# Two-layer modulated block: attention, mLSTM, convolution and pooling branches, convolutional FFN

A Trainium2 kernel in Tile, and a series of changes to it. Each change is traced through the code, then its result is given.

The kernel runs two layers over 512 main rows and 256 context rows, keeping the normalised input as high and low parts in `UH` and `UL` so that `PE` can multiply split operands. Python generators for attention, gates, modulation, mLSTM heads and branch merges are interleaved by `run`, which steps each at its own rate until all are exhausted. Most buffers are fixed-address tensors that `Pool` cuts out of one `slab` through `Arena`, so a later tensor often takes an earlier one's bytes. `mod_dve` sums weighted `w_mod` rows on `DVE`, folds partitions with a matmul, and `mod_finish` delivers each channel to `mods` or `gdram`. Engines and DMAs are ordered by semaphores that are generated from overlapping reads and writes in the order the code issues them.

## The inputs

The reference program's inputs, by name, type and shape:

~~~text
x: float32 [1, 512, 1024]
c: float32 [1, 1024]
ctx: float32 [1, 256, 1024]
c_ctx: float32 [1024]
w_mod: float32 [2, 1024, 6144]
b_mod: float32 [2, 6144]
norm_g: float32 [2, 4, 1024]
w_in: float32 [2, 1024, 8976]
mlstm_qk_conv: float32 [2, 3, 1024]
mlstm_gate_bias: float32 [2, 4, 4]
pool_w: float32 [2, 4, 128, 128]
pool_scale: float32 [2, 512]
attn_sink: float32 [2, 8]
sconv_w: float32 [2, 3, 512]
w_branch: float32 [2, 4, 512, 1024]
w_out: float32 [2, 1024, 1024]
ffn_up: float32 [2, 1024, 5632]
ffn_conv: float32 [2, 3, 5632]
ffn_down: float32 [2, 2816, 1024]
~~~

## The kernel

This version passes the check below. Parts that the changes do not touch are left out, as marked.

~~~python
import math
from itertools import cycle
from contextlib import ExitStack
import concourse.bass as bass
import concourse.tile as tile
from concourse import mybir
from concourse.bass import ds, ts
from concourse._compat import with_exitstack
F32 = mybir.dt.float32
F32R = mybir.dt.float32r
AF = mybir.ActivationFunctionType
ALU = mybir.AluOpType
AX = mybir.AxisListType
PSUM = bass.MemoryType.PSUM
P = 128
ARENA = 121 * 256
RATE_GATES = (1, 1.2)
RATE_MOD = 0.1
RATE_MID = 0.55
FIRST_GATES = (9, 18)
GATE_STOPS = (8, 16)
KV_CUT = (512, 256)
EDGES = ((0, 3, 6, 9, 12, 15, 17, 22), (0, 4, 8, 12, 15, 18, 22))
DOWN_ROWS = (5, 4)
DOWN_AHEAD = (2, 1)
D = 1024
KC = 8
TX = 512
TC = 256
T = 768
NT = 6
HM = 4
DFF = 2816
NF = DFF // P
EPS = 1e-6
O_Q, O_K, O_V, O_O, O_G, O_P = 0, 512, 1024, 1536, 2048, 2064
O_AQ, O_AK, O_AV = 2576, 3088, 3216
# ... lines 38 to 67 left out
):
    nc = tc.nc
    PE, ACT, DVE, POOL = nc.tensor, nc.scalar, nc.vector, nc.gpsimd
    uid = [0]
    def nm(s):
        uid[0] += 1
        return f"{s}_{uid[0]}"
    def pool(name, side):
        return tc.alloc_tile_pool(name=nm(name), bufs=1, side=side)
    def t(p, shape, tag, dt=F32, bufs=1):
        return p.tile(shape, dt, tag=tag, name=nm(tag), bufs=bufs)
    class Arena:
        def __init__(self, base, words):
            self.base = base
            self.free = [[0, words, 0]]
            self.clock = 0
        def take(self, n, top=False):
            n = (n + 7) // 8 * 8
            if top:
# ... lines 87 to 91 left out
                return off, n
            best = None
            runs, i = [], 0
            while i < len(self.free):
                k = i
                while k + 1 < len(self.free) and self.free[k][0] + self.free[k][1] == self.free[k + 1][0]:
                    k += 1
                runs.append((i, k, sum(f[1] for f in self.free[i : k + 1])))
                i = k + 1
            for i0, k0, run in runs:
                for i in range(i0, k0 + 1):
                    size, age = 0, 0
                    for k in range(i, k0 + 1):
                        size += self.free[k][1]
                        age = max(age, self.free[k][2])
                        if size >= n:
                            inside = self.free[i][0] > self.free[i0][0]
                            key = (inside, run > n, run, age)
                            if best is None or key < best[0]:
                                best = (key, i, k)
                            break
            if best is None:
                raise MemoryError(f"arena: {n} of {sum(f[1] for f in self.free)} words")
            _, i, k = best
# ... lines 116 to 120 left out
        def give(self, off, n):
            self.clock += 1
            self.free.append([off, n, self.clock])
            self.free.sort()
    class Pool:
        def __init__(self, top=False):
            self.tags = {}
            self.top = top
        def tile(self, shape, dt, tag, name=None, bufs=1):
            n = math.prod(shape[1:])
            slots = self.tags.setdefault(tag, [])
            if len(slots) < bufs:
                s = arena.take(n, self.top)
            else:
                s = slots.pop(0)
                assert s[1] >= n, tag
            slots.append(s)
            return at(name, shape, dt, arena.base + 4 * s[0])
        def place(self, tag):
            return arena.base + 4 * self.tags[tag][-1][0]
        def release(self, *tags):
            for tg in tags or list(self.tags):
                for s in self.tags.pop(tg):
                    arena.give(*s)
    class Scratch:
        def __init__(self, **places):
            self.places = places
            self.last = {}
        def tile(self, shape, dt, tag, name=None, bufs=1):
            if tag in self.places:
                self.last[tag] = self.places[tag].pop(0)
                self.places[tag].append(self.last[tag])
            else:
                self.last[tag] = slot("raw")
            return at(name, shape, dt, self.last[tag])
        def place(self, tag):
            return self.last[tag]
    RAW, WH = 5, 3
    words = 2 * KC * T + (RAW + WH) * 1024 + ARENA
    nc.alloc_sbuf_tensor("slab", [P, words], F32)
    base = nc.sbuf_base - 4 * words
    perm = pool("perm", "left")
    def at(name, shape, dt, off):
        return nc.alloc_sbuf_tensor_at(nm(name), shape, dt, offset=off).ap()
    UH = at("UH", [P, KC, T], F32R, base)
    UL = at("UL", [P, KC, T], F32R, base + 4 * KC * T)
    ring = base + 8 * KC * T
    arena = Arena(ring + 4096 * (RAW + WH), ARENA)
    slots = {
        "raw": [ring + 4096 * i for i in range(RAW)],
        "wh": [ring + 4096 * (RAW + i) for i in range(WH)],
    }
    def slot(kind):
        s = slots[kind].pop(0)
        slots[kind].append(s)
        return s
    def more_slots(raw):
        for _ in range(raw):
            slots["raw"].append(arena.base + 4 * arena.take(1024)[0])
    ps_ = {"mm": 2, "b2": 1, "b1": 2, "pool": tc.alloc_tile_pool(name="psum", bufs=1, space=PSUM)}
    def pst(tag, w):
        return ps_["pool"].tile([P, w], F32, tag=tag, name=nm(tag), bufs=ps_[tag])
    def mm():
        return pst("mm", 1024)
    def b2():
        return pst("b2", 1024)
    def b1():
        return pst("b1", 512)
    def small(tag, n, bufs):
        return perm.tile([P, n], F32, tag=tag, name=nm(tag), bufs=bufs)
# ... lines 191 to 195 left out
    mhalf = t(perm, [P, 1], "mhalf")
    POOL.memset(mhalf, -0.5)
    sel = t(perm, [P, 2, 2], "sel")
    POOL.memset(sel, 0.0)
    POOL.memset(sel[:, 0, 0:1], 1.0)
    POOL.memset(sel[:, 1, 1:2], 1.0)
    selr = t(perm, [P, 2, 2], "selr", F32R)
    ACT.copy(selr, sel)
    lnc = t(perm, [P, 1], "lnc")
    POOL.memset(lnc, -0.5 * math.log(P) - 2.0 * math.log(2.0))
    one = t(perm, [P, 1], "one")
    POOL.memset(one, 1.0)
    warm = t(perm, [P, 1], "warm")
    ACT.activation(warm, one, AF.Tanh)
# ... lines 210 to 216 left out
    sc = t(perm, [P, KC, 2], "sc")
    DVE.tensor_scalar(sc.rearrange("p k v -> p v k"), cth, 0.5, None, op0=ALU.mult)
    gates_d = [tc.dram_tile([32, P, T if i == 0 else TX], F32, name=f"gates{i}") for i in range(2)]
    gdram = tc.dram_tile([2, 2, 2, D], F32, name="gdram")
    x1d = tc.dram_tile([T, D], F32, name="x1d")
    x2d = tc.dram_tile([T, D], F32, name="x2d")
    rows_d = [tc.dram_tile([8, 1544], F32, name=f"rows{i}") for i in range(2)]
    low = [POOL]
    def split(raw):
        raw, off = raw
        h = at("wh", [P, 1024], F32R, slot("wh"))
        lo = at("wl", [P, 1024], F32R, off)
        ACT.copy(h, raw)
        low[0].tensor_sub(lo, raw, h.bitcast(F32))
        return h, lo
    def load(src, k):
        off = slot("raw")
        raw = at("raw", [P, 1024], F32, off)
        nc.sync.dma_start(raw.rearrange("p (k c) -> p k c", k=k), src)
        return raw, off
    ahead = {}
    def wcols(l, w, col):
        if (l, col) in ahead and w.tensor.name == w_in.tensor.name:
            return ahead.pop((l, col))
        return split(load(w[:, col : col + P].rearrange("(k p) c -> p k c", p=P), KC))
    def umap(part, q):
        a, b = {0: (0, TX), 1: (TX, T), None: (0, T)}[part]
        return [(UL if q else UH)[:, k, a:b] for k in range(KC)]
    def spans(hx, hc, cut=TX):
        return ([(0, c0, c0 + cut) for c0 in range(0, TX, cut)] if hx else []) + ([(1, TX, T)] if hc else [])
    def even(hc):
        return [(None, 0, T // 2), (None, T // 2, T)] if hc else [(0, 0, TX)]
    def wide(ps, hc):
        return ps[:, TX - T // 2 : TX + T // 2] if hc else ps
# ... lines 251 to 264 left out
    def proj(*args):
        for _ in proj_steps(*args):
            pass
    def fm_steps(wts, ps, sps, stops=(), parts=1):
        u = [{sp[0]: umap(sp[0], q) for sp in sps} for q in range(2)]
        return proj_steps(ps, *wts, u[0], u[1], KC, lambda i: i * P, sps, stops, parts)
    def fm(l, w, col, hc, place=mm):
        wts = wcols(l, w, col)
        ps = wide(place(), hc)
        for _ in fm_steps(wts, ps, even(hc)):
            pass
        return ps
# ... lines 277 to 293 left out
    def params(l, q):
        prow = perm.tile([P, P], F32, tag="prow", name=nm("prow"), bufs=1)
# ... lines 296 to 302 left out
        pc = perm.tile([P, 120], F32, tag="pcol", name=nm("pcol"), bufs=2)
        DVE.tensor_copy(pc, ps[:, 0:120])
        sk = perm.tile([P, 8], F32, tag="sink", name=nm("sink"), bufs=2)
        q.dma_start(sk, attn_sink[l].partition_broadcast(P))
        return pc, sk
    def conv_params(l):
        fc = perm.tile([P, 132], F32, tag="fcol", name=nm("fcol"), bufs=2)
        fr = ffn_conv[l].rearrange("n (k q) -> (n k) q", q=P)
        for i in range(2):
            fro = perm.tile([66, P], F32, tag="prow", name=nm("frow"), bufs=1)
            nc.sync.dma_start(fro, fr[66 * i : 66 * (i + 1), :])
            ps = b1()
            PE.transpose(ps[:, 0:66], fro, ident[0:66, 0:66])
            DVE.tensor_copy(fc[:, 66 * i : 66 * (i + 1)], ps[:, 0:66])
        return fc
    pcs = {}
    halves = (slice(0, D // 2), slice(D // 2, D))
    mods = [perm.tile([P, 6, KC, 2], F32, tag="mod", name=nm("mod"), bufs=2) for _ in range(2)]
    def mod_finish(l, ch, row, md, ks=slice(0, KC)):
# ... lines 322 to 340 left out
        elif ch in (2, 5):
            g = pc[:, 48 + (8 if ch == 2 else 24) :][:, 0:8]
            gc = md.tile([P, 2, KC], F32, tag="gc", name=nm("gc"), bufs=1)
# ... lines 344 to 348 left out
            gr = md.tile([16, P], F32, tag="gr", name=nm("gr"), bufs=1)
            DVE.tensor_copy(gr, ps2[0:16, 0:P])
            nc.sync.dma_start(gdram[l, ch // 3].rearrange("v (k q) -> (v k) q", q=P), gr)
    def mod_dve(l, ch, md):
        vs = (0, 1) if (l == 0 or ch < 2) else (0,)
        row = []
        for hf in range(2):
            acc = {v: md.tile([P, 512], F32, tag=f"macc{v}", name=nm("macc"), bufs=1) for v in vs}
            for k2 in range(4):
                mr = md.tile([P, 2, 512], F32, tag="mraw", name=nm("mraw"), bufs=2)
                nc.sync.dma_start(
                    mr,
                    w_mod[l, k2 * 256 : (k2 + 1) * 256, ch * D + hf * 512 : ch * D + (hf + 1) * 512].rearrange(
                        "(k p) c -> p k c", p=P
                    ),
                )
                for kk in range(2):
                    k = 2 * k2 + kk
                    for v in vs:
                        if k == 0:
                            DVE.tensor_scalar(acc[v], mr[:, kk], sc[:, k, v : v + 1], None, op0=ALU.mult)
                        else:
                            DVE.scalar_tensor_tensor(
                                acc[v], mr[:, kk], sc[:, k, v : v + 1], acc[v], op0=ALU.mult, op1=ALU.add
                            )
                if k2 == 1:
                    yield
            ps = b1()
            hi = at("mh", [P, 2, 512], F32R, md.place("mraw"))
            for i, v in enumerate(vs):
                lo = at("ml", [P, 512], F32R, md.place(f"macc{v}"))
                ACT.copy(hi[:, v], acc[v])
                low[0].tensor_sub(lo, acc[v], hi[:, v].bitcast(F32))
                for m in (hi[:, v], lo):
                    PE.matmul(
                        ps[0:2, :],
                        lhsT=selr[:, v, :],
                        rhs=m,
                        start=i == 0 and m is not lo,
                        stop=i == len(vs) - 1 and m is lo,
                    )
            r = md.tile([2, 512], F32, tag="mrow", name=nm("mrow"), bufs=2)
            ACT.copy(r, ps[0:2, :])
            row.append(r)
            yield
        mod_finish(l, ch, row, md)
    def mod_load(tag, ch, hf, k2, md):
        mr = md.tile([P, 2, 512], F32, tag=tag, name=nm(tag), bufs=4)
        nc.sync.dma_start(
            mr,
            w_mod[0, k2 * 256 : (k2 + 1) * 256, ch * D + hf * 512 : ch * D + (hf + 1) * 512].rearrange(
                "(k p) c -> p k c", p=P
            ),
        )
        return mr
    def mod_row(ch, hf, ps, md):
        r = md.tile([2, 512], F32, tag=f"row{ch}", name=nm("mrow"), bufs=2)
        ACT.copy(r, ps[0:2, :])
        mod_finish(0, ch, {hf: r}, md, slice(4 * hf, 4 * hf + 4))
    def mod_first(ch, hf, md):
        acc = [md.tile([P, 512], F32, tag=f"macc{v}", name=nm("macc"), bufs=1) for v in range(2)]
        for k2 in range(4):
            mr = mod_load("mraw", ch, hf, k2, md)
            for kk in range(2):
                k = 2 * k2 + kk
                for v in range(2):
                    if k == 0:
                        DVE.tensor_scalar(acc[v], mr[:, kk], sc[:, k, v : v + 1], None, op0=ALU.mult)
                    else:
                        DVE.scalar_tensor_tensor(
# ... lines 419 to 422 left out
        for v in range(2):
            PE.matmul(ps[0:2, :], lhsT=sel[:, v, :], rhs=acc[v], start=v == 0, stop=v == 1)
        mod_row(ch, hf, ps, md)
        yield
    def mod_pe(ch, hf, md):
        ps = b1()
        for k2 in range(4):
            mr = mod_load("praw", ch, hf, k2, md)
            for kk in range(2):
                k = 2 * k2 + kk
                PE.matmul(ps[0:2, :], lhsT=sc[:, k, :], rhs=mr[:, kk], start=k == 0, stop=k == KC - 1)
            yield
        mod_row(ch, hf, ps, md)
    def square(np_, ss, src):
        sq = np_.tile([P, D // 2], F32, tag="sq", name=nm("sq"), bufs=2)
        ACT.activation(sq, src, AF.Square, scale=D**-0.5, accum_out=ss)
    def rstd(s0, s1):
        ms = small("ms", 1, 6)
        POOL.tensor_scalar(ms, s0, s1, EPS, op0=ALU.add, op1=ALU.add)
        r = small("rs", 1, 6)
        POOL.tensor_tensor(r, ms, mhalf, op=ALU.pow)
        return r
    def to_u(np_, l, which, j0, xns, ks=range(KC)):
# ... lines 446 to 449 left out
        for k in ks:
# ... lines 451 to 453 left out
            tt = np_.tile([P, n], F32, tag="tt", name=nm("tt"), bufs=3)
# ... lines 455 to 460 left out
    def gains(np_, l, which, hc):
        gs = []
        for part in range(2 if hc else 1):
            g = np_.tile([P, D], F32, tag=f"gt{part}", name=nm("gt"), bufs=1)
            nc.sync.dma_start(g, gdram[l, which, part].partition_broadcast(P))
            gs.append(g)
        return gs
    def residual(np_, gs, j, y, src, v, dst, last):
        xr = np_.tile([P, D], F32, tag="xr", name=nm("xr"), bufs=2)
# ... lines 470 to 474 left out
        r = rstd(s0[:, 0:1], s0[:, 1:2])
        s1 = None if last else small("ss", 2, 8)
        for i, h in enumerate(halves):
            DVE.scalar_tensor_tensor(xr[:, h], v[:, h], r, xr[:, h], op0=ALU.mult, op1=ALU.add)
            if not last:
                square(np_, s1[:, i : i + 1], xr[:, h])
        nc.sync.dma_start(dst, xr)
        if not last:
            r = rstd(s1[:, 0:1], s1[:, 1:2])
            ACT.activation(v[:, halves[0]], xr[:, halves[0]], AF.Copy, scale=r)
            DVE.tensor_scalar(v[:, halves[1]], xr[:, halves[1]], r, None, op0=ALU.mult)
    def dwconv(dst, src, w, hc):
        n = T if hc else TX
        ACT.activation(dst[:, 0:n], src[:, 0:n], AF.Copy, scale=w[1])
        for a, b in ((0, TX),) + (((TX, T),) if hc else ()):
            DVE.scalar_tensor_tensor(
                dst[:, a + 1 : b], src[:, a : b - 1], w[0], dst[:, a + 1 : b], op0=ALU.mult, op1=ALU.add
            )
            DVE.scalar_tensor_tensor(
                dst[:, a : b - 1], src[:, a + 1 : b], w[2], dst[:, a : b - 1], op0=ALU.mult, op1=ALU.add
            )
    def gate_prep(l, gp, cols):
        graw = t(gp, [P, KC, 16], "graw")
        nc.sync.dma_start(graw, w_in[l][:, O_G : O_G + 16].rearrange("(k p) c -> p k c", p=P))
        gh = t(gp, [P, KC, 100], "gh", F32R)
        gl = t(gp, [P, KC, 100], "gl", F32R)
        DVE.memset(gh.bitcast(F32), 0.0)
        DVE.memset(gl.bitcast(F32), 0.0)
        brow = t(gp, [1, 100], "brow")
        DVE.memset(brow, 0.0)
        ones = t(gp, [1, 256], "ones")
        DVE.memset(ones, 1.0)
        for i, q in enumerate((0, 2, 1, 3)):
            s = graw[:, :, 4 * q : 4 * q + 4]
            ACT.copy(gh[:, :, 32 * i : 32 * i + 4], s)
            DVE.tensor_sub(gl[:, :, 32 * i : 32 * i + 4], s, gh[:, :, 32 * i : 32 * i + 4].bitcast(F32))
            nc.sync.dma_start(brow[:, 32 * i : 32 * i + 4], gate_bias[l, q : q + 1, :])
        ps = mm()
        for c0 in range(0, T, 256):
            PE.matmul(ps[0:100, c0 : c0 + 256], lhsT=brow, rhs=ones, start=True, stop=False)
            for pi, (w, u) in enumerate(((gh, UH), (gh, UL), (gl, UH))):
                for k in range(KC):
                    PE.matmul(
# ... lines 518 to 522 left out
                    )
        R = 36
        def row(tag, n=T):
            return gp.tile([R, n], F32, tag=tag, name=nm(tag), bufs=1)
        ig, lf = row("ig"), row("lf")
        for dst, p0 in ((ig, 0), (lf, 64)):
            DVE.memset(dst, 0.0)
            DVE.tensor_copy(dst[0:4, 0:TC], ps[32 * (p0 > 0) : 32 * (p0 > 0) + 4, TX:T])
            DVE.tensor_copy(dst[0:4, TC:T], ps[32 * (p0 > 0) : 32 * (p0 > 0) + 4, 0:TX])
            DVE.tensor_copy(dst[32:36, :], ps[64 + 32 * (p0 > 0) : 68 + 32 * (p0 > 0), 0:T][:, ::-1])
        t1 = row("t1")
        DVE.scalar_tensor_tensor(t1, lf, -1.0, lf, op0=ALU.mult, op1=ALU.max)
        ACT.activation(t1, t1, AF.Exp, scale=-1.0)
        ACT.activation(t1, t1, AF.Ln, bias=one[0:R])
        DVE.scalar_tensor_tensor(lf, lf, 0.0, t1, op0=ALU.min, op1=ALU.subtract)
        m = row("m")
        DVE.tensor_tensor_scan(m, lf, ig, 0.0, op0=ALU.add, op1=ALU.max)
        keep = row("t1")
        DVE.memset(keep, 1.0)
        DVE.memset(keep[:, 0:T:P], 0.0)
        b = row("b")
        DVE.tensor_tensor_scan(b, keep, lf, 0.0, op0=ALU.mult, op1=ALU.add)
        cs = row("ig2")
        DVE.tensor_sub(cs, ig, b)
        rr = b
        DVE.tensor_sub(rr, b, m)
        mp = row("mp", NT)
        DVE.memset(mp[:, 0:1], 0.0)
        DVE.tensor_copy(mp[:, 1:NT], m[:, P - 1 : T - 1 : P])
        stg = row("stg", 1544)
        dcy = row("dcy", 8)
        DVE.memset(dcy, 0.0)
        DVE.tensor_tensor(dcy[:, 0:NT], rr[:, P - 1 : T : P], mp, op=ALU.add)
        ACT.activation(stg[:, 1536:1544], dcy, AF.Exp)
        def natural(dst, src, fn):
            fn(dst[0:4, TX:T], src[0:4, 0:TC], lnc[0:4])
            fn(dst[0:4, 0:TX], src[0:4, TC:T], lnc[0:4])
            fn(dst[32:36, 0:T][:, ::-1], src[32:36, 0:T], lnc[32:36])
        DVE.memset(stg[:, 0:1536], 0.0)
        natural(stg[:, 0:T], rr, lambda o, i, b: DVE.tensor_copy(o, i))
        v3 = lambda a: a.rearrange("p (c t) -> p c t", t=P)
        t2 = row("ig")
        DVE.tensor_tensor(v3(t2), v3(rr), mp.unsqueeze(2).to_broadcast([R, NT, P]), op=ALU.add)
        natural(stg[:, T : 2 * T], t2, lambda o, i, b: ACT.activation(o, i, AF.Exp, bias=b))
        nc.sync.dma_start(rows_d[l][0:4, :], stg[0:4, :])
        nc.sync.dma_start(rows_d[l][4:8, :], stg[32:36, :])
        nat = []
        for i in range(3):
            n_ = row(f"nat{i}")
            DVE.memset(n_, 0.0)
            nat.append(n_)
        natural(nat[0], cs, lambda o, i, b: DVE.tensor_scalar(o, i, b, None, op0=ALU.add))
        t3 = row("lf")
        DVE.tensor_tensor(
            v3(t3), v3(cs), rr[:, P - 1 : T : P].unsqueeze(2).to_broadcast([R, NT, P]), op=ALU.add
        )
# ... lines 579 to 589 left out
    def att_prep(l, ap):
        rope = t(ap, [P, 2, TX], "rope")
        mask = t(ap, [P, 768], "mask")
        nc.scalar.dma_start(rope, k_rope)
        (nc.sync if l == 0 else nc.scalar).dma_start(mask, k_mask)
        kh = [t(ap, [P, T], f"kh{g}", F32R) for g in range(2)]
        kl = [t(ap, [P, T], f"kl{g}", F32R) for g in range(2)]
        vv = t(ap, [P, NT, 2, P], "vv", F32R)
        return rope, mask, kh, kl, vv
    def attention(l, ap, pools, kept, ys, pc, sk, mid):
        hc = l == 0
        rope, mask, kh, kl, vv = kept
        def roped(ps, hcx):
            n = T if hcx else TX
            q = ap.tile([P, T], F32, tag="qraw", name=nm("qraw"), bufs=2)
            ACT.copy(q[:, 0:n], ps[:, 0:n])
            pr = b1()
            PE.matmul(pr, lhsT=rotm, rhs=q[:, 0:TX], start=True, stop=True)
            tmp = ap.tile([P, TX], F32, tag="rtmp", name=nm("rtmp"), bufs=1)
            DVE.tensor_mul(tmp, pr, rope[:, 1])
            DVE.tensor_mul(q[:, 0:TX], q[:, 0:TX], rope[:, 0])
            DVE.tensor_add(q[:, 0:TX], q[:, 0:TX], tmp)
            return q
        psk, psv, *psq = fms(l, w_in[l], ((O_AK, True), (O_AV, True), (O_AQ, hc)), KV_CUT[l], 0, mid)
# ... lines 614 to 621 left out
        v = ap.tile([P, T], F32, tag="qraw", name=nm("qraw"), bufs=2)
# ... lines 623 to 630 left out
        yield
        bp = pools[0]
        av_part = iter(())
        for jq in range(4):
            q = roped(psq.pop() if psq else fm(l, w_in[l], O_AQ + jq * P, hc), hc)
            n = T if hc else TX
            X = bp.tile([P, 2, T], F32R, tag="X", name=nm("X"), bufs=2)
# ... lines 638 to 644 left out
            for i in range(6 if hc else 4):
                pt = bp.tile([P, 2, 648], F32, tag="pt", name=nm("pt"), bufs=2)
# ... lines 647 to 689 left out
                def finish(i=i, jq=jq, g=g, kts=kts, pt=pt):
                    av = b1()
                    last = None
                    def times(k0, kk, ph, pl):
                        for r in (ph, pl):
                            for a, kt in enumerate(kk):
                                PE.matmul(
                                    av[:, 0:256],
                                    lhsT=vv[:, kt, g, :],
                                    rhs=r[:, a * 256 : a * 256 + 256],
                                    start=k0 + a == 0 and r is ph,
                                    stop=k0 + a == len(kts) - 1 and r is pl,
                                )
                    for k0 in range(0, len(kts), 2):
# ... lines 704 to 713 left out
                        ph = bp.tile([P, 512], F32R, tag="ph", name=nm("ph"), bufs=2)
                        pl = bp.tile([P, 512], F32R, tag="pl", name=nm("pl"), bufs=2)
# ... lines 716 to 722 left out
                    lo = bp.tile([64, 256], F32, tag="avl", name=nm("avl"), bufs=1)
                    ACT.copy(lo, av[64:128, 0:256])
                    yr = bp.tile([P, P], F32, tag="yr", name=nm("yr"), bufs=2)
# ... lines 726 to 736 left out
    def mlstm_head(l, h, cols, pc, ml, ct, hml):
# ... lines 738 to 740 left out
        def conv_silu(col, f, tag, c):
            w = T if c else TX
            ps = fm(l, w_in[l], col, c)
            cv = ct.tile([P, T], F32, tag="ct", name=nm("cv"), bufs=2)
            dwconv(cv, ps, [pc[:, 80 + 8 * i + f :][:, 0:1] for i in range(3)], c)
            th = ct.tile([P, T], F32, tag="ct", name=nm("th"), bufs=2)
            ACT.activation(th[:, 0:w], cv[:, 0:w], AF.Tanh, scale=0.5)
            o = ml.tile([P, T], F32, tag=tag, name=nm(tag), bufs=1)
            DVE.scalar_tensor_tensor(o[:, 0:w], th[:, 0:w], 1.0, cv[:, 0:w], op0=ALU.add, op1=ALU.mult)
            return o
        def colap(q, j, d):
            return cols[:, j // 3, (j % 3) * 108 + q * 36 + 32 * d + h :][:, 0:1]
        k2 = conv_silu(O_K + h * P, 4 + h, "k2", True)
        ps = fm(l, w_in[l], O_V + h * P, True)
        vs = ct.tile([P, T], F32, tag="ct", name=nm("vs"), bufs=2)
        ACT.copy(vs, ps[:, 0:T])
        v1 = ml.tile([P, NT, 130], F32, tag="v1", name=nm("v1"), bufs=1)
# ... lines 758 to 763 left out
        kw = [ml.tile([P, NT, P], F32, tag=f"kw{d}", name=nm("kw"), bufs=1) for d in range(2)]
# ... lines 765 to 774 left out
        E = []
        ibs = []
        for d in range(2):
            rb = ml.tile([P, T], F32, tag="rb", name=nm("rb"), bufs=1)
            nc.sync.dma_start(rb, rows_d[l][4 * d + h, 0:T].partition_broadcast(P))
            e = ml.tile([P, NT, P], F32, tag=f"E{d}", name=nm("E"), bufs=1)
# ... lines 781 to 810 left out
        hs = ml.tile([P, NT, P], F32, tag="hs", name=nm("hs"), bufs=1)
        for d in range(2):
            order = [4, 5, 0, 1, 2, 3] if d == 0 else [5, 4, 3, 2, 1, 0]
            ib = ml.tile([P, 776], F32, tag="ib", name=nm("ib"), bufs=1)
            nc.sync.dma_start(ib, rows_d[l][4 * d + h, T : T + 776].partition_broadcast(P))
            C = [None]
            for a in range(2):
# ... lines 818 to 821 left out
                for i, j in enumerate(js):
                    ci = 3 * a + i
                    cn = ml.tile([P, 129], F32, tag="C", name=nm("C"), bufs=6)
# ... lines 825 to 836 left out
            qs = ml.tile([P, T], F32, tag="qs", name=nm("qs"), bufs=1)
            POOL.tensor_mul(qs[:, 0:n], q2[:, 0:n], ib[:, 0:n])
            yield
            A = b2()
# ... lines 841 to 847 left out
            for a in range(2):
# ... lines 849 to 863 left out
                else:
                    hb = ml.tile([P, 3, P], F32, tag="rb", name=nm("hb"), bufs=1)
# ... lines 866 to 869 left out
        th = ct.tile([P, T], F32, tag="ct", name=nm("th3"), bufs=2)
# ... lines 871 to 876 left out
    def new_ys(yp, hc):
        w = T if hc else TX
        both = [[yp.tile([P, w], F32R, tag=f"y{q}", name=nm("ys"), bufs=4) for _ in range(4)] for q in range(2)]
        views = lambda a, b: [[y[:, a:b] for y in ys] for ys in both]
        return {0: views(0, TX), 1: views(TX, T) if hc else None, None: both}
    def put_ys(ys, f, src, hc):
        for part, (a, b) in enumerate(((0, TX), (TX, T))):
            if part == 1 and not hc:
                continue
            h, lo = ys[part][0][f], ys[part][1][f]
            ACT.copy(h, src[:, a:b])
            DVE.tensor_sub(lo, src[:, a:b], h.bitcast(F32))
    def gate_tile(l, nb, f, p, stops=()):
        n = T if l == 0 else TX
        wts = wcols(l, w_in[l], O_BG + nb * D + f * P)
        pg = wide(mm(), l == 0)
        yield from fm_steps(wts, pg, even(l == 0), stops)
        th = p.tile([P, T], F32, tag="th", name=nm("bth"), bufs=2 if l == 0 else 4)
        ACT.activation(th[:, 0:n], pg[:, 0:n], AF.Tanh, scale=0.5)
        yield th
    def early_gates(l, nbs, p):
        n = T if l == 0 else TX
        for nb in nbs:
            for f in range(8):
                for th in gate_tile(l, nb, f, p, GATE_STOPS):
                    if th is None:
                        yield
                nc.sync.dma_start(gates_d[l][nb * 8 + f, :, 0:n], th[:, 0:n])
                yield
    def merge(l, nb, ys, acc, ct, first, kept, last=False):
# ... lines 907 to 910 left out
        for f in range(8):
            if kept:
                th = ct.tile([P, T], F32, tag="th", name=nm("bth"), bufs=2 if hc else 4)
# ... lines 914 to 935 left out
    def sconv_branch(l, ys, pc, ct):
        hc = l == 0
        n = T if hc else TX
        for f in range(4):
            pss = []
            for o in (O_S10, O_S11, O_S9):
                ps = fm(l, w_in[l], o + f * P, hc)
                if o == O_S10:
                    z = ct.tile([P, T], F32, tag="pd", name=nm("z"))
                    ACT.copy(z[:, 0:n], ps[:, 0:n])
                elif o == O_S11:
                    DVE.tensor_mul(z[:, 0:n], ps[:, 0:n], z[:, 0:n])
                    cv = ct.tile([P, T], F32, tag="sa", name=nm("zc"))
# ... lines 949 to 953 left out
    def pool_branch(l, ys, pc, ct):
        hc = l == 0
        n = T if hc else TX
        WD = 816
        for g in range(4):
            ps = fm(l, w_in[l], O_P + g * P, hc)
            pd = ct.tile([P, WD], F32, tag="pd", name=nm("pd"))
# ... lines 961 to 967 left out
            s = ct.tile([P, WD], F32, tag="sa", name=nm("s"))
            DVE.tensor_add(s[:, 1:wd], pd[:, 0 : wd - 1], pd[:, 1:wd])
            a, b = 1, wd
            for q in range(g):
                d = 1 << q
                s2 = ct.tile([P, WD], F32, tag=("sb", "sa")[q % 2], name=nm("s"))
                DVE.tensor_add(s2[:, a + d : b - d], s[:, a : b - 2 * d], s[:, a + 2 * d : b])
                s, a, b = s2, a + d, b - d
            iv = ct.tile([P, T], F32, tag="th", name=nm("iv"), bufs=2 if hc else 4)
# ... lines 977 to 980 left out
            def ending(g=g, iv=iv):
                pw = ct.tile([P, P], F32, tag="pw", name=nm("pw"), bufs=1)
                nc.sync.dma_start(pw, pool_w[l, g])
                yb = ct.tile([P, T], F32, tag=("sb", "sa")[g % 2], name=nm("yb"))
                for i, w in ((0, TX), (TX, TC)) if hc else ((0, TX),):
                    py = b1()
                    PE.matmul(py[:, 0:w], lhsT=pw, rhs=iv[:, i : i + w], start=True, stop=True)
                    ACT.activation(yb[:, i : i + w], py[:, 0:w], AF.Copy, scale=pc[:, 116 + g : 117 + g])
                put_ys(ys, g, yb, hc)
            if g:
                last()
            last = ending
            yield
        last()
        yield
    def run(*gens):
        live = [[g, r, 0.0] for g, r in gens]
        while live:
            for g in list(live):
                g[2] += g[1]
                while g[2] >= 1:
                    g[2] -= 1
                    try:
                        next(g[0])
                    except StopIteration:
                        live.remove(g)
                        break
    def seq(*gens):
        for g in gens:
            yield from g
    def xsrc(l, j):
        if l == 0:
            return x[0, j * P : (j + 1) * P, :] if j < 4 else ctx_in[0, (j - 4) * P : (j - 3) * P, :]
        return x2d[j * P : (j + 1) * P, :]
    n0 = Pool()
    xts = []
    def load_x(j):
        xt = n0.tile([P, D], F32, tag="x0" if j < 4 else "x1", name=nm("x0"), bufs=4)
        xts.append(xt)
        if j < 4:
            nc.sync.dma_start(xt, xsrc(0, j))
    def first(j):
        xt = xts[j]
        sq = n0.tile([P, D], F32, tag="sq", name=nm("sq"), bufs=1)
        ss = small("ss", 2, 8)
        ACT.activation(sq, xt, AF.Square, scale=D**-0.5, accum_out=ss[:, 0:1])
        r = rstd(ss[:, 0:1], 0.0)
        if j < 2:
            ACT.activation(xt, xt, AF.Copy, scale=r)
        else:
            DVE.tensor_scalar(xt, xt, r, None, op0=ALU.mult)
    def firsts():
        for j in range(4):
            yield
            load_x(j)
            first(j)
        for col in (O_AK, O_AV, O_AQ):
            ahead[0, col] = wcols(0, w_in[0], col)
        for j in (4, 5):
            load_x(j)
    pcs[0] = params(0, nc.scalar)
    for hf in range(2):
        run((mod_first(1, hf, n0), 1), (mod_pe(0, hf, n0), 1), (firsts() if hf == 0 else iter(()), 1))
        list(to_u(n0, 0, 0, 0, xts[0:4], range(4 * hf, 4 * hf + 4)))
    n0.release(*[tg for tg in n0.tags if tg not in ("x1", "sq", "tt")])
    def late():
        for j in (4, 5):
            nc.sync.dma_start(xts[j], xsrc(0, j))
            yield
        for j in (4, 5):
            first(j)
            yield
        yield from to_u(n0, 0, 0, 4, xts[4:6])
        n0.release()
    late = late()
    rotm = t(perm, [P, P], "rotm")
    nc.sync.dma_start(rotm, k_rot)
    for l in range(2):
        low[0] = DVE
        if l == 1:
            more_slots(raw=2)
        hc = l == 0
        njs = NT if hc else 4
        n = T if hc else TX
        pc, sk = pcs[l]
# ... lines 1066 to 1075 left out
        for g in (att, prep) + (gates,) * FIRST_GATES[l]:
            next(g)
        list(prep)
        gp.release()
        bp = Pool()
        pools.append(bp)
        side = [(gates, RATE_GATES[l])]
        if l == 0:
            side.append((mod_dve(0, 2, bp), RATE_MOD))
        run((att, 1), *side)
        bp.release()
        ap.release()
        mg = Pool()
        acc = [t(mg, [P, n], f"acc{f}") for f in range(8)]
        for tg in ("pd", "sa", "sb"):
            t(mg, [P, 816], tg)
        hml = [t(mg, [P, n], f"hml{f}") for f in range(4)]
        ml = Pool()
        def fills():
            yield from merge(l, 2, ys, acc, mg, True, True)
            y2 = new_ys(yp, hc)
            yield from sconv_branch(l, y2, pc, mg)
            yield from merge(l, 3, y2, acc, mg, False, True)
            y3 = new_ys(yp, hc)
            yield from pool_branch(l, y3, pc, mg)
            yield from merge(l, 1, y3, acc, mg, False, False)
        mp = Pool()
        y4 = {}
        def heads():
            for h in range(4):
                if h == 2:
                    list(mids)
                yield from mlstm_head(l, h, cols, pc, ml, mg, hml)
            ml.release()
            y4.update(new_ys(mp, hc))
            for f in range(4):
                put_ys(y4, f, hml[f], hc)
                yield
        mids = iter(())
        if l == 0:
            tmp = Scratch(
                macc0=[mg.place("hml2")], macc1=[mg.place("hml3")], mrow=[mg.place("sb"), mg.place("hml2")]
            )
            mids = seq(*[mod_dve(0, ch, tmp) for ch in (4, 3)])
        run((heads(), 1), (fills(), 1), (mids, RATE_MID))
        yp.release()
        mg.release("ct", "pd", "sa", "sb", "pw", *[f"hml{f}" for f in range(4)])
        wr = Pool()
        def rows(wr, w, k, bufs):
            raw, _ = load(w[k * P : (k + 1) * P, :].unsqueeze(1), 1)
            h = wr.tile([P, 1024], F32R, tag="wrh", name=nm("wrh"), bufs=bufs)
            lo = wr.tile([P, 1024], F32R, tag="wrl", name=nm("wrl"), bufs=bufs)
            ACT.copy(h, raw)
            low[0].tensor_sub(lo, raw, h.bitcast(F32))
            return h, lo
        fc = conv_params(l)
        ws = []
        if not hc:
            UH, UL = (at("U1", [P, KC, TX], F32R, base + 4 * KC * TX * i) for i in range(2))
            arena.give(-(RAW + WH) * 1024 - 2 * KC * TC, 2 * KC * TC)
        for k, _ in enumerate(merge(l, 0, y4, acc, mg, False, True, True)):
            if k < 6:
                ws.append(rows(wr, w_out[l], k, KC))
        mg.release("th")
        mp.release()
        ws += [rows(wr, w_out[l], k, KC) for k in range(len(ws), KC)]
        mg.release()
        yb = Pool()
        y = [t(yb, [P, D], f"y{j}") for j in range(njs)]
        np_ = Pool()
        gs = gains(np_, l, 0, hc)
        late = iter(())
        for j in range(njs):
            ps = mm() if j % 3 < 2 else b2()
# ... lines 1150 to 1159 left out
            if j % 2 == 0:
                list(late)
            residual(np_, gs, j, ps, xsrc(l, j), y[j], x1d[j * P : (j + 1) * P, :], False)
            if j % 2:
                late = to_u(np_, l, 1, j - 1, y[j - 1 : j + 1])
        wr.release()
        wr = Pool()
        fp = Pool()
        if l == 1:
            more_slots(raw=4)
        ring = cycle((mm, mm, b2))
        pss = []
        def up_pair(f):
# ... lines 1173 to 1178 left out
            for q in range(2):
                ps = pss.pop(0) if pss else fm(l, ffn_up[l], cols[q], hc, lambda: next(ring)())
                cvt = fp.tile([P, T], F32, tag="cv", name=nm("fcv"), bufs=3)
                dwconv(cvt, ps, [fc[:, 44 * i + 22 * q + f :][:, 0:1] for i in range(3)], hc)
                cv.append(cvt)
            ACT.activation(cv[0][:, 0:n], cv[0][:, 0:n], AF.Silu)
            DVE.tensor_mul(cv[1][:, 0:n], cv[0][:, 0:n], cv[1][:, 0:n])
            ah = wr.tile([P, n], F32R, tag="ah", name=nm("ah"), bufs=5)
            al = wr.tile([P, n], F32R, tag="al", name=nm("al"), bufs=5)
# ... lines 1188 to 1190 left out
        def down(av, ws, j, ps, i0, i1, hs=(halves,)):
            for hh in hs:
                for i in range(i0, i1):
                    for pi, (q, r) in enumerate(((0, 0), (0, 1), (1, 0))):
                        for h in hh:
                            PE.matmul(
                                ps[:, h],
                                lhsT=av[i][q][:, j * P : (j + 1) * P],
                                rhs=ws[i][r][:, h],
                                start=pi == 0 and i == 0,
                                stop=pi == 2 and i == len(av) - 1,
                            )
        def ffn():
            edges = EDGES[l]
            pairs = [up_pair(0)]
            for g in range(len(edges) - 1):
                lo, hi = edges[g], edges[g + 1]
                while len(pairs) < hi:
                    pairs.append(up_pair(len(pairs)))
                    yield
                ws = [rows(wr, ffn_down[l], f, DOWN_ROWS[l]) for f in range(lo, hi)]
                if hi < NF:
                    pairs.append(up_pair(hi))
                    yield
                if hi == NF:
                    break
                for j in range(njs):
                    ps = next(ring)()
                    down(pairs[lo:hi], ws, j, ps, 0, hi - lo)
                    if g == 0:
                        ACT.copy(y[j], ps)
                    else:
                        DVE.tensor_add(y[j], ps, y[j])
                yield
            ffn.last = (pairs[lo:hi], ws)
        if l == 0:
            pcs[1] = params(1, nc.sync)
            up = ffn()
            for _ in range(2):
                next(up)
            run((up, 1), (seq(mod_dve(0, 5, fp), *[mod_dve(1, ch, fp) for ch in (1, 0, 2, 4, 3, 5)]), 1.3))
        else:
            run((ffn(), 1))
        fp.release()
        np_ = Pool()
        av, ws = ffn.last
        gs = gains(np_, l, 1, hc)
        late = iter(())
        pss = []
        for j in range(DOWN_AHEAD[l]):
            pss.append(next(ring)())
            down(av, ws, j, pss[j], 0, len(av) - 1)
        for j in range(njs):
# ... lines 1244 to 1246 left out
            else:
                pss.append(next(ring)())
                down(av, ws, j, pss[j], 0, len(av), [halves[0:1], halves[1:2]] if end else [halves])
            if j % 2 == 0:
                list(late)
            for h in halves if end else [slice(0, D)]:
                DVE.tensor_add(y[j][:, h], pss[j][:, h], y[j][:, h])
            dst = x2d[j * P : (j + 1) * P, :] if l == 0 else out[0, j * P : (j + 1) * P, :]
            residual(np_, gs, j, y[j], x1d[j * P : (j + 1) * P, :], y[j], dst, l == 1)
            if l == 0 and j % 2:
                late = to_u(np_, 1, 0, j - 1, y[j - 1 : j + 1])
        if l == 0:
            def ending(np_, yb, late):
                yield from late
                np_.release()
                yb.release()
# ... lines 1263 to 1272 left out
_INS = [
# ... lines 1274 to 1293 left out
_OUTS = [((1, 512, 1024), "float32")]
def _constants():
# ... lines 1296 to 1310 left out
    mask = np.zeros((P, 768), f)
    i, j = np.arange(P)[:, None], np.arange(P)[None, :]
    mask[:, 256:384] = np.where(j >= i, 0.0, -1e30)
    mask[:, 512:640] = np.where(j <= i, 0.0, -1e30)
# ... lines 1315 to 1321 left out
def kernel(**inputs):
# ... lines 1323 to 1330 left out
    for name, a in src:
        a = _np.ascontiguousarray(a)
        arrays[name] = a
        args.append(nc.dram_tensor(name, a.shape, _mybir.dt.from_np(a.dtype), kind="ExternalInput").ap())
    for i, (shape, dtype) in enumerate(_OUTS):
        dt = _mybir.dt.from_np(_np.dtype(dtype))
        args.append(nc.dram_tensor(f"out_{i}_dram", shape, dt, kind="ExternalOutput").ap())
# ... lines 1338 to 1343 left out
~~~

## The check

Each version is built for the chip and then run in the instruction-level simulator with its race detector on. The run must end, and the outputs must be finite and agree with the reference within bounds. A version can fail by a data race (a PSUM bank conflict among them), a semaphore race, a deadlock, NaN or inf, wrong values, a read of memory that it has not written, or a refusal by the build. The simulator fills memory that was never written with NaN and refuses most reads of bytes that still belong to an earlier tile. Tile gives a tile its slot at its first write; tiles of one tag take their slots in the order in which the code first writes them, while other ready work may be reordered; a deadlock over slots is found when the kernel is built.

## Change 1, to the kernel above

~~~diff
--- before.py
+++ after.py
@@ -15,8 +15,7 @@
 P = 128
 ARENA = 121 * 256
 RATE_GATES = (1, 1.2)
-RATE_MOD = 0.1
-RATE_MID = 0.55
+RATE_MOD = 0.25
 FIRST_GATES = (9, 18)
 GATE_STOPS = (8, 16)
 KV_CUT = (512, 256)
@@ -142,19 +141,6 @@
             for tg in tags or list(self.tags):
                 for s in self.tags.pop(tg):
                     arena.give(*s)
-    class Scratch:
-        def __init__(self, **places):
-            self.places = places
-            self.last = {}
-        def tile(self, shape, dt, tag, name=None, bufs=1):
-            if tag in self.places:
-                self.last[tag] = self.places[tag].pop(0)
-                self.places[tag].append(self.last[tag])
-            else:
-                self.last[tag] = slot("raw")
-            return at(name, shape, dt, self.last[tag])
-        def place(self, tag):
-            return self.last[tag]
     RAW, WH = 5, 3
     words = 2 * KC * T + (RAW + WH) * 1024 + ARENA
     nc.alloc_sbuf_tensor("slab", [P, words], F32)
@@ -498,12 +484,12 @@
         nc.sync.dma_start(graw, w_in[l][:, O_G : O_G + 16].rearrange("(k p) c -> p k c", p=P))
         gh = t(gp, [P, KC, 100], "gh", F32R)
         gl = t(gp, [P, KC, 100], "gl", F32R)
-        DVE.memset(gh.bitcast(F32), 0.0)
-        DVE.memset(gl.bitcast(F32), 0.0)
+        POOL.memset(gh.bitcast(F32), 0.0)
+        POOL.memset(gl.bitcast(F32), 0.0)
         brow = t(gp, [1, 100], "brow")
-        DVE.memset(brow, 0.0)
+        POOL.memset(brow, 0.0)
         ones = t(gp, [1, 256], "ones")
-        DVE.memset(ones, 1.0)
+        POOL.memset(ones, 1.0)
         for i, q in enumerate((0, 2, 1, 3)):
             s = graw[:, :, 4 * q : 4 * q + 4]
             ACT.copy(gh[:, :, 32 * i : 32 * i + 4], s)
@@ -526,7 +512,7 @@
             return gp.tile([R, n], F32, tag=tag, name=nm(tag), bufs=1)
         ig, lf = row("ig"), row("lf")
         for dst, p0 in ((ig, 0), (lf, 64)):
-            DVE.memset(dst, 0.0)
+            POOL.memset(dst, 0.0)
             DVE.tensor_copy(dst[0:4, 0:TC], ps[32 * (p0 > 0) : 32 * (p0 > 0) + 4, TX:T])
             DVE.tensor_copy(dst[0:4, TC:T], ps[32 * (p0 > 0) : 32 * (p0 > 0) + 4, 0:TX])
             DVE.tensor_copy(dst[32:36, :], ps[64 + 32 * (p0 > 0) : 68 + 32 * (p0 > 0), 0:T][:, ::-1])
@@ -538,8 +524,8 @@
         m = row("m")
         DVE.tensor_tensor_scan(m, lf, ig, 0.0, op0=ALU.add, op1=ALU.max)
         keep = row("t1")
-        DVE.memset(keep, 1.0)
-        DVE.memset(keep[:, 0:T:P], 0.0)
+        POOL.memset(keep, 1.0)
+        POOL.memset(keep[:, 0:T:P], 0.0)
         b = row("b")
         DVE.tensor_tensor_scan(b, keep, lf, 0.0, op0=ALU.mult, op1=ALU.add)
         cs = row("ig2")
@@ -551,14 +537,14 @@
         DVE.tensor_copy(mp[:, 1:NT], m[:, P - 1 : T - 1 : P])
         stg = row("stg", 1544)
         dcy = row("dcy", 8)
-        DVE.memset(dcy, 0.0)
+        POOL.memset(dcy, 0.0)
         DVE.tensor_tensor(dcy[:, 0:NT], rr[:, P - 1 : T : P], mp, op=ALU.add)
         ACT.activation(stg[:, 1536:1544], dcy, AF.Exp)
         def natural(dst, src, fn):
             fn(dst[0:4, TX:T], src[0:4, 0:TC], lnc[0:4])
             fn(dst[0:4, 0:TX], src[0:4, TC:T], lnc[0:4])
             fn(dst[32:36, 0:T][:, ::-1], src[32:36, 0:T], lnc[32:36])
-        DVE.memset(stg[:, 0:1536], 0.0)
+        POOL.memset(stg[:, 0:1536], 0.0)
         natural(stg[:, 0:T], rr, lambda o, i, b: DVE.tensor_copy(o, i))
         v3 = lambda a: a.rearrange("p (c t) -> p c t", t=P)
         t2 = row("ig")
@@ -569,7 +555,7 @@
         nat = []
         for i in range(3):
             n_ = row(f"nat{i}")
-            DVE.memset(n_, 0.0)
+            POOL.memset(n_, 0.0)
             nat.append(n_)
         natural(nat[0], cs, lambda o, i, b: DVE.tensor_scalar(o, i, b, None, op0=ALU.add))
         t3 = row("lf")
@@ -1056,7 +1042,7 @@
     rotm = t(perm, [P, P], "rotm")
     nc.sync.dma_start(rotm, k_rot)
     for l in range(2):
-        low[0] = DVE
+        low[0] = POOL
         if l == 1:
             more_slots(raw=2)
         hc = l == 0
@@ -1081,10 +1067,11 @@
         pools.append(bp)
         side = [(gates, RATE_GATES[l])]
         if l == 0:
-            side.append((mod_dve(0, 2, bp), RATE_MOD))
+            side.append((seq(*[mod_dve(0, ch, bp) for ch in (2, 4, 3, 5)]), RATE_MOD))
         run((att, 1), *side)
         bp.release()
         ap.release()
+        low[0] = DVE
         mg = Pool()
         acc = [t(mg, [P, n], f"acc{f}") for f in range(8)]
         for tg in ("pd", "sa", "sb"):
@@ -1103,21 +1090,13 @@
         y4 = {}
         def heads():
             for h in range(4):
-                if h == 2:
-                    list(mids)
                 yield from mlstm_head(l, h, cols, pc, ml, mg, hml)
             ml.release()
             y4.update(new_ys(mp, hc))
             for f in range(4):
                 put_ys(y4, f, hml[f], hc)
                 yield
-        mids = iter(())
-        if l == 0:
-            tmp = Scratch(
-                macc0=[mg.place("hml2")], macc1=[mg.place("hml3")], mrow=[mg.place("sb"), mg.place("hml2")]
-            )
-            mids = seq(*[mod_dve(0, ch, tmp) for ch in (4, 3)])
-        run((heads(), 1), (fills(), 1), (mids, RATE_MID))
+        run((heads(), 1), (fills(), 1))
         yp.release()
         mg.release("ct", "pd", "sa", "sb", "pw", *[f"hml{f}" for f in range(4)])
         wr = Pool()
@@ -1228,7 +1207,7 @@
             up = ffn()
             for _ in range(2):
                 next(up)
-            run((up, 1), (seq(mod_dve(0, 5, fp), *[mod_dve(1, ch, fp) for ch in (1, 0, 2, 4, 3, 5)]), 1.3))
+            run((up, 1), (seq(*[mod_dve(1, ch, fp) for ch in (1, 0, 2, 4, 3, 5)]), 1))
         else:
             run((ffn(), 1))
         fp.release()
~~~

The change computes layer 0's modulation channels 4, 3 and 5 beside attention in `bp` with channel 2, drops `Scratch`, moves most `gate_prep` memsets to `POOL`, and uses `POOL` for `low[0]` through attention. Two things are to be checked: whether every channel's `macc`, `mraw` and `mrow` bytes are consumed before reuse or `bp.release()`, and whether each `POOL.memset` is ordered against other engines' accesses to its bytes.

`mod_dve` takes `macc0` and `macc1` with one slot, `mraw` and `mrow` with two, so channels 4, 3 and 5 cycle through channel 2's slots. In each half `mh` overlays the last `mraw` slot after `DVE` has read it, and `ml` overlays its own `acc[v]` element for element. A channel's two halves fill both `mrow` slots, and `mod_finish(l, ch, row, md)` is issued before the next channel's first `mrow`. Every reuse overlaps in address, so it carries a wait. Four yields per channel make 16; the 17th step ends the sequence, and `while live` holds `bp.release()` behind it.

`POOL.memset` of `gh`, `gl`, `brow`, `ig`, `lf`, `dcy`, `stg[:, 0:1536]` and each `nat` row precedes the partial writers of the same bytes, `ones` precedes its matmuls, and `keep` follows the `DVE` read of `t1`; each pair crosses engines with a wait. Both `keep` memsets cover partitions 0 to 35, and their overlap carries a wait too, although both are on `POOL`. All these bytes are in SBUF, which `POOL` can reach.

Verdict: it passes the check.

Result: the version passed the check.

## Change 2, on top of change 1

~~~diff
--- before.py
+++ after.py
@@ -512,7 +512,7 @@
             return gp.tile([R, n], F32, tag=tag, name=nm(tag), bufs=1)
         ig, lf = row("ig"), row("lf")
         for dst, p0 in ((ig, 0), (lf, 64)):
-            POOL.memset(dst, 0.0)
+            DVE.memset(dst, 0.0)
             DVE.tensor_copy(dst[0:4, 0:TC], ps[32 * (p0 > 0) : 32 * (p0 > 0) + 4, TX:T])
             DVE.tensor_copy(dst[0:4, TC:T], ps[32 * (p0 > 0) : 32 * (p0 > 0) + 4, 0:TX])
             DVE.tensor_copy(dst[32:36, :], ps[64 + 32 * (p0 > 0) : 68 + 32 * (p0 > 0), 0:T][:, ::-1])
@@ -524,8 +524,8 @@
         m = row("m")
         DVE.tensor_tensor_scan(m, lf, ig, 0.0, op0=ALU.add, op1=ALU.max)
         keep = row("t1")
-        POOL.memset(keep, 1.0)
-        POOL.memset(keep[:, 0:T:P], 0.0)
+        DVE.memset(keep, 1.0)
+        DVE.memset(keep[:, 0:T:P], 0.0)
         b = row("b")
         DVE.tensor_tensor_scan(b, keep, lf, 0.0, op0=ALU.mult, op1=ALU.add)
         cs = row("ig2")
@@ -533,7 +533,7 @@
         rr = b
         DVE.tensor_sub(rr, b, m)
         mp = row("mp", NT)
-        DVE.memset(mp[:, 0:1], 0.0)
+        POOL.memset(mp[:, 0:1], 0.0)
         DVE.tensor_copy(mp[:, 1:NT], m[:, P - 1 : T - 1 : P])
         stg = row("stg", 1544)
         dcy = row("dcy", 8)
@@ -1067,7 +1067,7 @@
         pools.append(bp)
         side = [(gates, RATE_GATES[l])]
         if l == 0:
-            side.append((seq(*[mod_dve(0, ch, bp) for ch in (2, 4, 3, 5)]), RATE_MOD))
+            side.append((mod_dve(0, 2, bp), RATE_MOD))
         run((att, 1), *side)
         bp.release()
         ap.release()
~~~

The change returns the `ig`, `lf` and `keep` memsets to `DVE`, moves the `mp` memset to `POOL`, and reduces the attention-side modulation work to `mod_dve(0, 2, bp)`. Two things are to be checked: whether layer 0's channels 3, 4 and 5 are written to `mods` and `gdram` before `to_u` and `gains` read them, and whether `mp[:, 0:1]` is zeroed before `DVE` reads `mp`.

`to_u` takes `mods[l][:, 3 * which + 1]` and `mods[l][:, 3 * which]`, so `to_u(np_, l, 1, ...)` needs layer 0's channels 3 and 4 in `mods[0]`. In the version it starts from, the sequence `(2, 4, 3, 5)` beside attention carries them. Here that entry is `mod_dve(0, 2, bp)`. `mod_first(1, hf, n0)` and `mod_pe(0, hf, n0)` cover channels 1 and 0, and the calls beside `ffn` are `mod_dve(1, ch, fp)`, whose layer 1 values belong to the other `mod` tile. The first `late` of layer 0's output loop, made at `j` = 1 and drained at `j` = 2, therefore reads `mods[0]` bytes that nothing wrote.

Channel 5 is a second fault: `gains(np_, l, 1, hc)` reads an unfilled `gdram[0, 1]`. It is issued after `ffn`, whose projections consume the `UH` and `UL` that this `to_u` produces, so `mods[0]` is met first.

`POOL.memset(mp[:, 0:1], 0.0)` is issued before the `dcy` addition that reads column 0, and that overlap carries a wait. The modulation tile alone stops the kernel.

Verdict: it reads memory that it has not written, or goes out of bounds.

Result: the version read memory that it had not written, or went out of bounds.

~~~text
RuntimeError: Attempt to read data for sbuf tensor mod_16_100 (id: 20) accessed memory that's uninitialized
~~~

## Change 3, on top of change 1

~~~diff
--- before.py
+++ after.py
@@ -512,7 +512,7 @@
             return gp.tile([R, n], F32, tag=tag, name=nm(tag), bufs=1)
         ig, lf = row("ig"), row("lf")
         for dst, p0 in ((ig, 0), (lf, 64)):
-            POOL.memset(dst, 0.0)
+            DVE.memset(dst, 0.0)
             DVE.tensor_copy(dst[0:4, 0:TC], ps[32 * (p0 > 0) : 32 * (p0 > 0) + 4, TX:T])
             DVE.tensor_copy(dst[0:4, TC:T], ps[32 * (p0 > 0) : 32 * (p0 > 0) + 4, 0:TX])
             DVE.tensor_copy(dst[32:36, :], ps[64 + 32 * (p0 > 0) : 68 + 32 * (p0 > 0), 0:T][:, ::-1])
@@ -524,8 +524,8 @@
         m = row("m")
         DVE.tensor_tensor_scan(m, lf, ig, 0.0, op0=ALU.add, op1=ALU.max)
         keep = row("t1")
-        POOL.memset(keep, 1.0)
-        POOL.memset(keep[:, 0:T:P], 0.0)
+        DVE.memset(keep, 1.0)
+        DVE.memset(keep[:, 0:T:P], 0.0)
         b = row("b")
         DVE.tensor_tensor_scan(b, keep, lf, 0.0, op0=ALU.mult, op1=ALU.add)
         cs = row("ig2")
@@ -533,7 +533,7 @@
         rr = b
         DVE.tensor_sub(rr, b, m)
         mp = row("mp", NT)
-        DVE.memset(mp[:, 0:1], 0.0)
+        POOL.memset(mp[:, 0:1], 0.0)
         DVE.tensor_copy(mp[:, 1:NT], m[:, P - 1 : T - 1 : P])
         stg = row("stg", 1544)
         dcy = row("dcy", 8)
~~~

The change returns the `ig`, `lf` and `keep` memsets in `gate_prep` to `DVE` and moves the memset of `mp[:, 0:1]` to `POOL`. Two things are to be checked: whether the `POOL.memset` of `mp[:, 0:1]` is ordered before the reads of `mp` that form `dcy` and `t2`, and whether the `keep` memsets follow the last read of `t1`, whose bytes they take.

`mp` has six columns. `POOL` zeroes column 0 and `DVE.tensor_copy` fills columns 1 to 5, so the writers do not overlap. The `dcy` addition is the first reader of column 0; it is issued after the memset and on another engine, so the overlap gives it a wait on `POOL`'s completion. The addition into `t2` reads the same unchanged column, so it depends on the memset too and also sees zero.

`keep = row("t1")` asks for a tag with one slot, so `keep` lies on `t1`. The two `ACT.activation` calls rewrite `t1` in place, and `DVE.scalar_tensor_tensor(lf, lf, 0.0, t1, ...)` is its last reader, waiting for the second of them. The scan into `m` comes next, then `DVE.memset(keep, 1.0)`, whose bytes overlap those of `t1`, so a wait keeps it behind the reader, although both are on `DVE`. The memset of `keep[:, 0:T:P]` then clears columns 0, 128, 256, 384, 512 and 640, and the scan into `b` reads `keep` behind a wait on both. The `ig` and `lf` memsets likewise precede the `DVE` copies into rows 0 to 3 and 32 to 35.

Verdict: it passes the check.

Result: the version passed the check.

## Change 4, to the kernel above

~~~diff
--- before.py
+++ after.py
@@ -498,12 +498,12 @@
         nc.sync.dma_start(graw, w_in[l][:, O_G : O_G + 16].rearrange("(k p) c -> p k c", p=P))
         gh = t(gp, [P, KC, 100], "gh", F32R)
         gl = t(gp, [P, KC, 100], "gl", F32R)
-        DVE.memset(gh.bitcast(F32), 0.0)
-        DVE.memset(gl.bitcast(F32), 0.0)
+        POOL.memset(gh.bitcast(F32), 0.0)
+        POOL.memset(gl.bitcast(F32), 0.0)
         brow = t(gp, [1, 100], "brow")
-        DVE.memset(brow, 0.0)
+        POOL.memset(brow, 0.0)
         ones = t(gp, [1, 256], "ones")
-        DVE.memset(ones, 1.0)
+        POOL.memset(ones, 1.0)
         for i, q in enumerate((0, 2, 1, 3)):
             s = graw[:, :, 4 * q : 4 * q + 4]
             ACT.copy(gh[:, :, 32 * i : 32 * i + 4], s)
~~~

The change moves the four memsets of `gh`, `gl`, `brow` and `ones` at the start of `gate_prep` from `DVE` to `POOL`. Two things are to be checked: whether the memsets of `gh` and `gl` land before `ACT.copy` and `DVE.tensor_sub` write their column slices, and whether the memset of `brow` lands before the `gate_bias` DMAs write into it.

`gh` and `gl` are [128, 8, 100]. `POOL.memset` is issued on each whole tile before the loop, and the loop then writes four columns at 0, 32, 64 and 96 for each of the 8 chunks. `ACT.copy` overlaps the memset of `gh` and `DVE.tensor_sub` that of `gl`, so each first writer waits for `POOL`'s completion, which covers all 128 partitions. `DVE.tensor_sub` also waits for the `ACT.copy` whose `gh` slice it reads. The matmuls read 100 columns per chunk: 16 from the loop and 84 zeros from `POOL`, with waits on both sources.

`brow` is [1, 100]. Its memset is issued before the four `nc.sync.dma_start` calls that write `brow[:, 32 * i : 32 * i + 4]`. The Trainium skill's "DMA: Bandwidth & Descriptors" says a DMA's semaphore wait is held on the issuing sequencer before dispatch, so the bias bytes leave only after the zeros have landed. The matmul with `lhsT=brow` waits for those DMAs, and with `rhs=ones` for the fourth memset. All four tiles lie in SBUF, within `POOL`'s reach.

Verdict: it passes the check.

Result: the version passed the check.
